# A change to a kernel

A Trainium2 kernel in raw Bass. Each change is traced through the code before it is run; then its result is given, and at the end why.

## The inputs

From the reference program:

~~~python
D_MODEL = 1024
BATCH = 1
SEQ = 256
DEPTH = 2
HEAD_DIM = 64
MOBA_HEADS = 8
SB_HEADS = 8
MOBA_WIDTH = MOBA_HEADS * HEAD_DIM
SB_WIDTH = SB_HEADS * HEAD_DIM
ATTN_IN = 3 * (MOBA_WIDTH + SB_WIDTH)
ATTN_OUT = MOBA_WIDTH + SB_WIDTH
MOBA_BLOCK = 256
MOBA_TOPK = 3
MOBA_Q_CHUNK = 32
SB_Q_BLOCK = 128
ROPE_THETA = 500000.0
ROPE_DIMS = HEAD_DIM // 4
GDN_HEADS = 8
GDN_HEAD_DIM = 128
GDN_WIDTH = GDN_HEADS * GDN_HEAD_DIM
GDN_IN = 4 * GDN_WIDTH + 2 * GDN_HEADS
GDN_CONV = 4
GDN_CHUNK = 64
FFN_HIDDEN = -(-8 * D_MODEL // (3 * 256)) * 256
N_EVEN = (DEPTH + 1) // 2
N_ODD = DEPTH // 2
EPS = 1e-6
CTX_LEN = 256
GRID_W = 64
D_FF = 2816
N_MOD = 9
D_MIX = 1024
F_GROUPS = 4
F_GROUP_DIM = 64
F_W = F_GROUPS * F_GROUP_DIM
CONV_HEADS = 4
CONV_HEAD_DIM = 64
CONV_W = CONV_HEADS * CONV_HEAD_DIM
CONV_K = 3
MLA_HEADS = 8
QK_NOPE = 64
QK_ROPE = 32
V_DIM = 64
Q_LORA = 384
KV_LORA = 256
MLA_OUT = MLA_HEADS * V_DIM
ROPE_BASE = 10000.0
AXIS_ROPE = QK_ROPE // 2
Q_BLOCK = 128
def setup_inputs(seed=0):
    out = dict(first_inputs(seed))
    for name, value in second_inputs(seed + 1).items():
        if name != "x":
            out[name + "_2"] = value
    return out
def setup_inputs(seed=0):
    import zlib
    import numpy as np
    out = dict(_drawn_inputs(seed))
    spreads = {}
    factors = {'norm_mix_g': 2.749,
     'gdn_norm_g': 4.95,
     'ctx_2': 3.817,
     'ffn1_norm_2': 8.0,
     'mix_norm_2': 5.676,
     'q_norm_2': 38.927,
     'kv_norm_2': 41.057,
     'ffn2_norm_2': 42.153,
     'final_norm_2': 8.129}
    for name, (base, spread) in spreads.items():
        noise = np.random.default_rng([zlib.crc32(name.encode()), seed]).standard_normal(out[name].shape)
        drawn = base * np.exp(spread * noise) if base else spread * noise
        out[name] = jnp.asarray(drawn.astype(out[name].dtype))
    for name, factor in factors.items():
        out[name] = (out[name] * factor).astype(out[name].dtype)
    return out
~~~

## The kernel

This version passes the check below. Parts that the changes do not touch are left out, as marked.

~~~python
from contextlib import ExitStack
import numpy as np
import concourse.bass as bass
from concourse import mybir
F32 = mybir.dt.float32
F32R = mybir.dt.float32r
I32 = mybir.dt.int32
ACT = mybir.ActivationFunctionType
ALU = mybir.AluOpType
AX_X = mybir.AxisListType.X
P = 128
D = 1024
KD = D // P
# ... lines 14 to 23 left out
MLA_SCALE = float(MLA_QK) ** -0.5
F_DIM = 64
ROPE_THETA = 500000.0
MOD1, MOD2 = 6, 9
RING = 4
AHEAD = 3
# ... lines 30 to 36 stand in the diff
def constants():
    p = np.arange(P)[:, None]
    f = np.arange(P)[None, :]
    c = {}
    c["ident"] = (p == f) * 1.0
    c["ones"] = np.ones((P, P))
# ... lines 43 to 90 left out
    at, cols = {}, []
    for name, a in c.items():
        at[name] = (sum(x.shape[1] for x in cols), a.shape[1])
# ... lines 94 to 96 left out
VECTOR_TILES = (
    (("ada_b", 96), ("c", 8), ("c_2", 8), ("c_ctx_2", 8)),
    (("b_mod_2", 72), ("norm_mix_g", 16), ("norm_ffn_g", 16), ("final_norm_g", 8), ("gdn_norm_g", 1)),
    (("b_mod_2'", 72), ("ffn1_norm_2", 16), ("mix_norm_2", 16), ("ffn2_norm_2", 16), ("final_norm_2", 8)),
# ... lines 101 to 103 left out
    at = {}
    for n, rows in enumerate(VECTOR_TILES):
# ... lines 106 to 127 left out
    st = [("setup",), ("modulation", "first", 0, FIRST_UNITS)]
# ... lines 129 to 156 left out
    for layer in range(2):
# ... lines 158 to 175 left out
def number(stages):
    g = h_blocks = a_blocks = units = norms = subs = silus = sqs = ssqs = 0
    slot_dmas = [0] * RING
    tiles = []
    conv = 0
    for i, s in enumerate(stages):
        if isinstance(s, Linear):
# ... lines 183 to 189 left out
            for j in range(s.n):
# ... lines 191 to 193 left out
                tiles.append((s, j))
# ... lines 195 to 209 left out
        elif s[0] == "modulation":
# ... lines 211 to 235 left out
    return tiles
def build(nc, dram, out, stages):
    tiles = number(stages)
    table, const_at = constants()
    vec_at = vector_columns()
    with ExitStack() as stack:
        def sb(name, shape, dt=F32):
            return stack.enter_context(nc.sbuf_tensor(name, shape, dt))
        def sem(name):
            return stack.enter_context(nc.semaphore(name))
        SLOT = KD * P
        raw = sb("raw", [P, RING, SLOT])
        w_hi = sb("w_hi", [P, RING, SLOT], F32R)
        w_lo = sb("w_lo", [P, RING, SLOT], F32R)
        x = sb("x", [P, KD, 2 * T])
        h_hi = sb("h_hi", [P, KD, 2 * T], F32R)
        h_lo = sb("h_lo", [P, KD, 2 * T], F32R)
        ada_raw = sb("ada_raw", [P, 2, 2, HALF])
        ada_acc = sb("ada_acc", [P, 2, HALF])
        mod1 = sb("mod1", [P, 2 * MOD1 * KD])
        mod2 = sb("mod2", [P, 2, 2 * MOD2 * KD])
# ... lines 257 to 262 stand in the diff
        rstd = sb("rstd", [P, 2 * T])
        tmp = sb("tmp", [P, 4, T])
        heads_c = sb("heads_c", [P, 2, HEADS])
        base = nc.sbuf_base
        limit = nc.sbuf_usable_end
        def at(name, kib, shape, dt=F32):
            offset = (base + 63) // 64 * 64 + int(kib * 1024)
            size = int(np.prod(shape[1:])) * 4
            assert offset + size <= limit, (name, offset + size - limit)
            return nc.alloc_sbuf_tensor_at(name, shape, dt, offset=offset)
        a_hi = at("a_hi", 0, [P, KD, 2 * T], F32R)
        a_lo = at("a_lo", 16, [P, KD, 2 * T], F32R)
        silu_g = at("silu_g", 32, [P, 2, 2 * T])
        a_f = at("a_f", 36, [P, 2, 2 * T])
        x_in = at("x_in", 0, [P, 2, D])
        ctx_in = at("ctx_in", 8, [P, 2, D])
# ... lines 279 to 285 stand in the diff
        v_tok = at("v_tok", 33, [P, NT, D])
        sc = at("sc", 41, [P, 2, 3 * P])
        scn = at("scn", 44, [P, 2, 3 * P])
        pr = at("pr", 47, [P, 2, 3 * P])
        pt = at("pt", 50, [P, 2, 3 * P])
# ... lines 291 to 324 left out
        p2 = at("p2", 28, [P, 2, 2, 2 * T])
        pt2 = at("pt2", 36, [P, 2, 4, T])
        stat2 = at("stat2", 44, [P, 16, 8])
        ps = stack.enter_context(nc.psum_tensor("ps", [P, 8, 2 * T], F32))
        def const(name, k=None):
# ... lines 330 to 336 stand in the diff
        s_vecT = sem("vectors_transposed")
        s_vec = sem("vector_columns_ready")
        s_zero = sem("vector_rows_cleared")
        s_cond = sem("conditions_ready")
        s_xT = sem("input_block_transposed")
        s_xcopy = sem("input_block_copied")
        s_ang = sem("angles_ready")
        s_rope = sem("rope_tables_ready")
        s_raw = [sem(f"raw_tile_loaded_{k}") for k in range(RING)]
        s_hi = sem("tile_hi_written")
        s_lo = sem("tile_lo_written")
        s_tile = sem("tile_multiplied")
        s_evac = sem("tile_result_taken")
        s_ada_in = [sem(f"modulation_rows_loaded_{k}") for k in range(2)]
        s_ada_use = sem("modulation_rows_used")
        s_ada_T = sem("modulation_sums_transposed")
        s_mod = sem("modulation_columns_written")
        s_silu = sem("silu_done")
        s_ahi = sem("hidden_hi_written")
        s_alo = sem("hidden_lo_written")
        s_sq = sem("residual_squared")
        s_ssq = sem("square_sums_ready")
        s_ssT = sem("square_sums_over_partitions")
        s_rstd = sem("rstd_ready")
        s_nt = sem("normed_block_ready")
        s_nhi = sem("normed_block_hi_written")
        s_h = sem("h_block_written")
        s_conv = sem("conv_tap_added")
        s_outT = sem("output_block_transposed")
        s_outc = sem("output_copied")
        s_out = sem("output_stored")
        act_chain, dve_chain = sem("scalar_step"), sem("vector_step")
        done = {}
        def event(name):
            if name not in done:
                done[name] = sem(name)
            return done[name]
        def w_rows(lin):
            name, layer = lin.weight
            r = dram[name][layer][lin.row0:lin.row0 + lin.kt * P, :]
# ... lines 377 to 393 left out
        def spread(a, n):
            return a.unsqueeze(1).to_broadcast([P, n, a.shape[-1]])
        def tiles_before(st):
            i = next(n for n, s in enumerate(stages) if s is st)
            return sum(s.n for s in stages[:i] if isinstance(s, Linear))
# ... lines 399 to 419 left out
        def attention_tensor(pe, st):
            mm, tr = nc.tensor.matmul, nc.tensor.transpose
            pe.wait_ge(s_evac, tiles_before(st))
            pe.wait_ge(s_mod, units_before(st))
# ... lines 424 to 482 left out
        def attention_scalar(act, st):
            for m in range(4):
                act.wait_ge(event("values_turned"), m + 1)
                dst = v_tok[:, :, 2 * m * P:(2 * m + 2) * P].rearrange("p t (i n) -> p i t n", i=2)
                nc.scalar.copy(dst, ps[:, 4 + m, :].rearrange("p (i t n) -> p i t n", i=2, t=NT)).then_inc(event("v_tok_written"), 1)
# ... lines 488 to 498 left out
            def out_weights(u):
                if u < 8:
                    act.wait_ge(event("middle"), u + 1)
                    nc.scalar.copy(pt[:, u % 2], ps[:, 2 + u % 2, 0:3 * P]).then_inc(event("weights_out"), 1)
# ... lines 503 to 505 left out
            for i in range(18):
# ... lines 507 to 510 left out
                if i >= 3 and i % 2:
                    b = (i - 3) // 2
                    act.wait_ge(event("pair_attended"), b + 1)
                    nc.scalar.copy(h_hi[:, b, 0:T], ps[:, 4 + b % 2, 0:T]).then_inc(event("att_hi"), 1)
# ... lines 515 to 574 left out
        def delta_tensor(pe, st):
            mm, tr = nc.tensor.matmul, nc.tensor.transpose
            pe.wait_ge(s_silu, delta_silus(st))
            pe.wait_ge(s_mod, units_before(st))
# ... lines 579 to 673 left out
        def delta_scalar(act, st):
            A = nc.scalar.activation
            act.wait_ge(s_silu, delta_silus(st))
            act.wait_ge(event("ab_copied"), 1)
            A(gates[:, 3], gates[:, 1], ACT.Sigmoid).then_inc(event("beta_ready"), 1)
# ... lines 679 to 681 left out
            A(gates[:, 2], gates[:, 2], ACT.Ln, bias=1.0).then_inc(event("gate_logs"), 1)
            for j in range(8):
                if j >= 2:
                    act.wait_ge(event("qk_sums"), j - 1)
                A(sq[:, j % 2], blk(2 * j, 2), ACT.Square).then_inc(event("qk_squared"), 1)
# ... lines 687 to 689 left out
            for j in range(8):
                act.wait_ge(event("qk_logs"), j + 1)
                A(qk_r[:, j], qk_r[:, j], ACT.Exp, scale=-0.5).then_inc(event("qk_rstd"), 1)
            act.wait_ge(event("g_cumulated"), 1)
            A(gates[:, 2], gates[:, 1], ACT.Exp)
            A(gates[:, 4], gates[:, 0], ACT.Exp).then_inc(event("gate_exps"), 1)
            for G in range(2):
                for s, gr in ((0, 2 * G), (1, 2 * G + 1)):
                    act.wait_ge(event("decay_logs"), gr + 1)
                    A(q_g[:, s], ps[:, 4 * s, :].rearrange("p (i c n) -> p i c n", i=2, c=2)[:, :, 1, :], ACT.Exp)
                    A(d_e[s], d_c[s], ACT.Exp).then_inc(event("decays"), 1)
                for level in range(7):
                    for s in range(2):
# ... lines 703 to 706 left out
                        nc.scalar.copy(inv_t[:, s], ps[:, s, :].rearrange("p (m n) -> p m n", m=4)).then_inc(event("merge_bx_copied"), 1)
                groups = ((0, 2 * G), (1, 2 * G + 1))
                for s, gr in groups:
                    act.wait_ge(event("delta_out"), gr + 1)
                    A(o_sq[:, s], ps[:, 4 * s, :], ACT.Square).then_inc(event("delta_squared"), 1)
# ... lines 712 to 715 left out
                for s, gr in groups:
                    A(rstd_of(s), rstd_of(s), ACT.Exp, scale=-0.5).then_inc(event("delta_rstd"), 1)
                for s, gr in groups:
                    act.wait_ge(event("delta_gated"), gr + 1)
                    nc.scalar.copy(h_hi[:, 2 * gr:2 * gr + 2, 0:T], o_sq[:, s].rearrange("p (b n) -> p b n", b=2)).then_inc(event("delta_hi"), 1)
# ... lines 721 to 725 left out
        def delta_vector(dve, st):
# ... lines 727 to 743 left out
            flat = lambda n: gates[:, n].rearrange("p c h -> p (c h)")
            link(dve, V.tensor_copy(flat(0), ps[:, 1, 0:16]), "dve")
            V.tensor_tensor(flat(1), ps[:, 1, 16:32], flat(0), ALU.subtract).then_inc(event("g_cumulated"), 1)
# ... lines 747 to 842 left out
        def mixer_tensor(pe, st):
            mm = nc.tensor.matmul
            layer, n_s = st[1], 2 - st[1]
            pe.wait_ge(s_evac, tiles_before(st))
            pe.wait_ge(s_mod, units_before(st))
# ... lines 848 to 875 left out
        def mixer_scalar(act, st):
            layer, n_s = st[1], 2 - st[1]
            b, nb = 4 * mixer_base(st), 2 * mixer_base(st)
            act.wait_ge(s_evac, tiles_before(st))
            def fourier_out(i):
                f, c = i % 2, i // 2
                act.wait_ge(event("fourier_done"), b + i + 1)
                nc.scalar.copy(h_hi[:, f, cols(c)], ps[:, 2 + i % 2, 0:T]).then_inc(event("mixed_hi"), 1)
            for i in range(2 * n_s):
# ... lines 885 to 887 left out
                nc.scalar.copy(fm[:, i % 2], ps[:, i % 2, :].rearrange("p (t n) -> p t n", t=NT)).then_inc(event("fourier_copied"), 1)
# ... lines 889 to 898 left out
            for i in range(2):
                lb = lat_base(st)
                for k, (blk_, dst, c) in enumerate(latent_parts(n_s)[i]):
                    n = lb + (0 if i == 0 else 4) + k
                    act.wait_ge(event("latent_scaled"), n + 1)
                    nc.scalar.copy(lat_hi[:, dst, cols(c)], tmp[:, n % 4]).then_inc(event("latent_hi"), 1)
            for f in range(2):
                act.wait_ge(event("conv_mixed"), nb + f + 1)
                nc.scalar.copy(h_hi[:, 2 + f, 0:n_s * T], cv[:, f, 0:n_s * T]).then_inc(event("conv_hi"), 1)
# ... lines 908 to 912 left out
        def mixer_vector(dve, st):
            V = nc.vector
            layer, n_s = st[1], 2 - st[1]
# ... lines 916 to 976 left out
        def mla_tensor(pe, st):
            mm, tr = nc.tensor.matmul, nc.tensor.transpose
# ... lines 979 to 1031 left out
        def mla_scalar(act, st):
            units, b0, L = mla_units(st), mla_base(st), mixer_base(st)
            for h in range(HEADS):
                act.wait_ge(event("v2_turned"), 8 * L + h + 1)
                v = ps[:, 4 + h % 2, :].rearrange("p (t n) -> p t n", t=4)[:, :, DH:P]
                nc.scalar.copy(v_tok2[:, :, h * DH:(h + 1) * DH], v).then_inc(event("v_tok2_written"), 1)
                nc.scalar.copy(kv[DH:MLA_QK, h, :], proj2[DH:MLA_QK, 13, :]).then_inc(event("keys_whole"), 1)
# ... lines 1039 to 1046 left out
            for i in range(n + 2):
                if i < n:
                    exps(i)
                if 1 <= i < n + 1:
                    nk = units[i - 1][3]
                    act.wait_ge(event("mla_turned"), b0 + i)
                    nc.scalar.copy(pt2[:, (i - 1) % 2, 0:nk // P, 0:P], ps[:, 4, 0:nk].rearrange("p (k n) -> p k n", n=P)).then_inc(event("mla_copied_act"), 1)
                if i >= 3 and i % 2:
                    b = (i - 3) // 2
                    act.wait_ge(event("mla_pair"), b0 // 2 + b + 1)
                    nc.scalar.copy(h_hi[:, 4 + b % 4, cols(b // 4)], ps[:, 6 + b % 2, 0:T]).then_inc(event("mla_hi"), 1)
# ... lines 1058 to 1098 left out
        def lat_blocks(lin):
            i = next(n for n, s in enumerate(stages) if s is lin)
            total = 0
            for s in stages[:i]:
                if not isinstance(s, Linear) and s[0] == "mixer":
                    total += 4 + 3 * (1 if s[1] else 2)
            return total
        block = stack.enter_context(nc.Block())
# ... lines 1107 to 1129 stand in the diff
                sp.dma_start(heads_c[:, 0, :], dram["gdn_a_log"].to_broadcast([P, HEADS])).then_inc(s_rest, 16)
                sp.dma_start(heads_c[:, 1, :], dram["gdn_dt_bias"].to_broadcast([P, HEADS])).then_inc(s_rest, 16)
            def load(lin, j, b):
                g = lin.g0 + (j if b is None else BODY * b + j)
                first = lin.g0 + j
                slot = first % RING
                if not (isinstance(g, int) and g < RING):
                    sp.wait_ge(s_lo, g - RING + 1)
                rows = w_rows(lin)
                dst = raw[:, slot, 0:lin.kt * P].rearrange("p (k n) -> p k n", k=lin.kt)
                for to, col, n in lin.pieces(j, b):
                    src = rows[:, :, bass.ds(col, n)]
                    sp.dma_start(dst[:, :, to:to + n], src).then_inc(s_raw[slot], 16)
            def unit_pair(ada, k, u):
                which, first, unit0 = ada
                name, per = ("ada_w", 2 * MOD1) if which == "first" else ("w_mod_2", 2 * MOD2)
# ... lines 1146 to 1169 stand in the diff
                ada = (st.ada[0], st.ada[1], st.unit0) if st.ada else None
                for j in range(BODY if st.loads is None else st.n):
                    if st.g0 + j >= FIRST_UNITS:
                        load(st, j, None)
                    if pending and j < BODY:
                        unit_pair(pending[0], j, pending[1])
                pending = None
                if st.loads is None:
                    with_unit = min(hosted + 1, st.bodies)
                    over_bodies(sp, st, with_unit, lambda b: [(load(st, k, b), unit_pair(ada, k, b + (st.unit0 - 1))) for k in range(BODY)], 1)
                    over_bodies(sp, st, st.bodies, lambda b: [load(st, k, b) for k in range(BODY)], max(with_unit, 1))
                if hosted and hosted == st.bodies:
                    pending = (ada, st.unit0 + hosted - 1)
            for k in range(BODY if pending else 0):
                unit_pair(pending[0], k, pending[1])
            if any(not isinstance(s, Linear) and s[0] == "norm" and s[1] == "final" for s in stages):
                sp.wait_ge(s_outc, 2)
            sp.dma_start(out[0].rearrange("(t p) d -> p t d", p=P), y_out[:]).then_inc(s_out, 16)
            sp.wait_ge(s_out, 16)
        @block.gpsimd
        def _(pool):
            for st in stages:
                if isinstance(st, Linear):
# ... lines 1193 to 1207 left out
        def _(pe):
            mm, tr = nc.tensor.matmul, nc.tensor.transpose
            def tile(lin, j, b, h_waits):
                g = lin.g0 + (j if b is None else BODY * b + j)
# ... lines 1212 to 1214 left out
                src = lin.more.get("source", "h")
                s0 = lin.more.get("source0", 0)
                hi, lo = {"h": (h_hi, h_lo), "a": (a_hi, a_lo), "lat": (lat_hi, lat_lo)}[src]
                pe.wait_ge(s_lo, g + 1)
                if not (isinstance(g, int) and g < RING):
# ... lines 1220 to 1227 left out
            def unit_sums(lin_ada, unit0, b):
                dual = lin_ada[0] == "second"
                pe.wait_ge(s_ada_use, KD * (unit0 + b + 1))
                if not (isinstance(b, int) and unit0 + b == 0):
                    pe.wait_ge(s_mod, unit0 + b)
                for c in range(2 if dual else 1):
# ... lines 1234 to 1239 stand in the diff
            def waits(lin):
                src = lin.more.get("source", "h")
                if src == "a":
                    return lambda k: (s_alo, lin.a0 - lin.kt + k + 1)
                if src == "lat":
                    total = lat_blocks(lin)
                    return lambda k: (event("lat_written"), total)
                i = next(n for n, s in enumerate(stages) if s is lin)
                prev = stages[i - 1]
                if not isinstance(prev, Linear) and prev[0] == "norm":
# ... lines 1250 to 1252 left out
            def linear(lin):
                w = waits(lin)
                hosted, before = lin.ada[2] if lin.ada else 0, carried(lin)
                def body(b, first=None):
                    for k in range(BODY):
                        if isinstance(b, int):
                            tile(lin, BODY * b + k, None, first if k == 0 else None)
                        else:
                            tile(lin, k, b, None)
                        if k == 0 and not isinstance(b, int):
                            if hosted:
                                unit_sums(lin.ada, lin.unit0 - 1, b)
                        elif k == 0 and 1 <= b <= hosted:
                            unit_sums(lin.ada, lin.unit0 - 1, b)
                        elif k == 0 and b == 0 and before:
                            unit_sums(before.ada, lin.unit0 - 1, 0)
                if lin.loads is None:
# ... lines 1270 to 1275 left out
                    if hosted == lin.bodies and not carries(lin):
                        unit_sums(lin.ada, lin.unit0, hosted - 1)
                else:
                    for j in range(lin.n):
                        tile(lin, j, None, w if j == 0 else None)
            for st in stages:
# ... lines 1282 to 1291 stand in the diff
                            pe.wait_ge(s_xcopy, k - 3)
                        for t in range(2):
# ... lines 1294 to 1305 stand in the diff
                        norm_sums(st[3], at_["ssq"])
                    if st[1] == "final":
                        for k in range(KD):
                            pe.wait_ge(s_nt, at_["subs"] + k + 1)
                            if k >= 4:
                                pe.wait_ge(s_outc, 1)
                            for t in range(2):
                                last = tr(ps[:, 2 * (k // 4) + t, (k % 4) * P:(k % 4 + 1) * P], x[:, k, t * P:(t + 1) * P], ident)
# ... lines 1314 to 1323 left out
        def tile_of(g):
            return tiles[g] if g < len(tiles) else None
        def steps_of(eng, lin, ahead, epilogue, split, after_body, last_of_body=None):
            def straight(j):
                nxt = tile_of(lin.g0 + j + ahead)
                if nxt:
                    split(nxt[0], nxt[1], None)
                k, b = j % BODY, j // BODY
# ... lines 1332 to 1336 left out
                if last_of_body is not None and k == BODY - 1:
                    last_of_body(lin, b)
            loops = lin.bodies - 1 if lin.loads is None and lin.bodies >= 3 else 0
            def body(b):
                for k in range(BODY):
                    split(lin, k + ahead, b)
# ... lines 1343 to 1347 left out
            if loops:
                for j in range(BODY):
                    straight(j)
                over_bodies(eng, lin, loops, body, 1)
            for j in range(loops * BODY, lin.n):
                straight(j)
        def split_index(lin, j, b):
            g = lin.g0 + (j if b is None else BODY * b + j)
            return g, (lin.g0 + j) % RING
        def raw_count(lin, j, b):
            if b is None:
                return 16 * lin.dmas[j]
            return 16 * (lin.dmas[j % BODY] + j // BODY) + 16 * b
        @block.scalar
        def _(act):
            A = nc.scalar.activation
            def split(lin, j, b):
                g, slot = split_index(lin, j, b)
                n = lin.kt * P
                act.wait_ge(s_raw[slot], raw_count(lin, j, b))
                if not (isinstance(g, int) and g < RING):
                    act.wait_ge(s_tile, g - RING + 1)
                nc.scalar.copy(w_hi[:, slot, 0:n], raw[:, slot, 0:n]).then_inc(s_hi, 1)
            def epilogue(lin, j, b):
                g, slot = split_index(lin, j, b)
                n = lin.tokens
                act.wait_ge(s_hi, g + AHEAD + 2 if b is not None else min(g + AHEAD + 2, len(tiles)))
                if lin.kind == "swiglu":
                    if j % 2 == 0:
                        act.wait_ge(s_tile, g + 1)
                        A(silu_g[:, (j // 2) % 2, 0:n], ps[:, slot, 0:n], ACT.Silu).then_inc(s_silu, 1)
                    else:
                        act.wait_ge(s_evac, g + 1)
                        blk_ = j // 2 if b is None else 2 * b + j // 2
                        dst = a_hi[:, blk_, 0:n] if isinstance(blk_, int) else \
                            a_hi[:].rearrange("p k n -> p (k n)")[:, bass.ds(b * (4 * T) + (j // 2) * 2 * T, n)]
                        nc.scalar.copy(dst, a_f[:, (j // 2) % 2, 0:n]).then_inc(s_ahi, 1)
                elif lin.kind == "project":
                    act.wait_ge(s_tile, g + 1)
                    dst = proj[:, j * T:(j + 1) * T] if b is None else proj[:, bass.ds(b * (BODY * T) + j * T, T)]
                    nc.scalar.copy(dst, ps[:, slot, 0:n]).then_inc(s_evac, 1)
                elif lin.kind in ("delta_in", "delta_gate"):
                    act.wait_ge(s_evac, g + 1)
                    t0 = (0 if lin.kind == "delta_in" else 24) + j
                    dst = proj[:, t0 * T:(t0 + 1) * T] if b is None else proj[:, bass.ds(b * (BODY * T) + t0 * T, T)]
                    f = ACT.Silu if t0 < 32 else ACT.Copy
                    A(dst, y_conv[:, j % 2], f).then_inc(s_silu, 1)
                elif lin.kind == "residual" and lin.more["last"]:
                    act.wait_ge(s_evac, g + 1)
                    A(sq[:, j % 2, 0:n], x[:, j, 0:n], ACT.Square).then_inc(s_sq, 1)
            for st in stages:
# ... lines 1399 to 1408 stand in the diff
                        act.wait_ge(s_xcopy, k + 1)
# ... lines 1410 to 1415 stand in the diff
                    mode, which, tokens, a0 = st[1:]
                    act.wait_ge(s_ssT, a0["n"] + 1)
                    link(act, A(rstd[:, 0:tokens], ps[:, NORM_BANK, 0:tokens], ACT.Ln, scale=1.0 / D, bias=const("eps")), "act")
                    A(rstd[:, 0:tokens], rstd[:, 0:tokens], ACT.Exp, scale=-0.5).then_inc(s_rstd, 1)
                    if mode == "mod":
                        i = a0["subs"]
                        for k in range(KD):
                            for c in streams(tokens):
                                act.wait_ge(s_nt, i + 1)
                                A(h_hi[:, k, cols(c)], tmp[:, i % 4], ACT.Identity, bias=coef[:, c, 1, k:k + 1]).then_inc(s_nhi, 1)
                                i += 1
                        if a0["n"] == 0:
                            act.wait_ge(s_ang, 1)
                            A(rope[:, 1, :], ang[:, 0, :], ACT.Sin).then_inc(s_rope, 1)
                            A(rope[:, 0, :], ang[:, 1, :], ACT.Sin, scale=-1.0, bias=const("half_pi")).then_inc(s_rope, 1)
                    if mode == "replace":
                        for k in range(KD):
# ... lines 1433 to 1435 left out
                            A(sq[:, k % 2, 0:T], x[:, k, 0:T], ACT.Square).then_inc(s_sq, 1)
# ... lines 1437 to 1445 left out
        def _(dve):
            V = nc.vector
            def split(lin, j, b):
                g, slot = split_index(lin, j, b)
                n = lin.kt * P
                dve.wait_ge(s_hi, g + 1)
                V.tensor_tensor(w_lo[:, slot, 0:n], raw[:, slot, 0:n], w_hi[:, slot, 0:n].bitcast(F32), ALU.subtract).then_inc(s_lo, 1)
            def mod_columns(which, c, u, n, b=None):
                t = mod1[:] if which == "first" else mod2[:, c]
                return t[:, 4 * u:4 * u + n] if b is None else t[:, bass.ds(b * 4 + 4 * u, n)]
# ... lines 1456 to 1468 stand in the diff
                    row = 2 * k + i
                    for c in range(2 if dual else 1):
                        col = (c + 1 if dual else 0) * KD + row
                        if row:
                            if c == 0:
                                dve.wait_ge(s_ada_use, total * KD + row)
                            last = V.scalar_tensor_tensor(out=ada_acc[:, c], in0=rows[:, i], scalar=cond[:, col:col + 1],
                                                          in1=ada_acc[:, c], op0=ALU.mult, op1=ALU.add)
                        else:
                            last = V.tensor_scalar(ada_acc[:, c], rows[:, i], cond[:, col:col + 1], None, ALU.mult)
                    last.then_inc(s_ada_use, 1)
            def ada_sum(which, first, u_run, b):
                dual = which == "second"
                dve.wait_ge(s_ada_T, u_run + b + 1)
                for c in range(2 if dual else 1):
                    dst = mod_columns(which, c, first, 4, b)
                    last = V.tensor_reduce(dst, ps[:, ADA_A + c, :].rearrange("p (q n) -> p q n", q=4), AX_X, ALU.add)
                last.then_inc(s_mod, 1)
            def after_body(lin, k, b):
                hosted = lin.ada[2] if lin.ada else 0
                known = isinstance(b, int)
                if k == 0:
                    if known and b == 0:
                        before = carried(lin)
                        if before:
                            ada_sum(before.ada[0], before.ada[1] + before.ada[2] - 1, lin.unit0 - 1, 0)
                    elif hosted and (not known or b <= hosted):
                        ada_sum(lin.ada[0], lin.ada[1] - 1, lin.unit0 - 1, b)
                if hosted and (not known or b < hosted):
                    ada_rows(lin.ada[0], k, lin.unit0, b)
            def last_of_body(lin, b):
                if lin.ada and b == lin.bodies - 1 and b < lin.ada[2] and not carries(lin):
                    ada_sum(lin.ada[0], lin.ada[1], lin.unit0, b)
            def angles():
                dve.wait_ge(s_rest, 64)
                link(dve, V.tensor_copy(ang[:, 2, :], pos_i[:]), "dve")
                link(dve, V.tensor_scalar(ang[:, 0, :], ang[:, 2, :], const("freq"), None, ALU.mult), "dve")
                magic = 12582912.0
                link(dve, V.tensor_scalar(ang[:, 1, :], ang[:, 0, :], 1.0 / (2 * np.pi), magic, ALU.mult, ALU.add), "dve")
                link(dve, V.tensor_scalar(ang[:, 1, :], ang[:, 1, :], magic, None, ALU.subtract), "dve")
                c1 = 6.28125
                c2 = float(np.float32(np.round((2 * np.pi - c1) * 2 ** 19) / 2 ** 19))
                c3 = float(np.float32(2 * np.pi - c1 - c2))
                for cc_ in (c1, c2, c3):
                    link(dve, V.scalar_tensor_tensor(out=ang[:, 0, :], in0=ang[:, 1, :], scalar=-cc_, in1=ang[:, 0, :], op0=ALU.mult, op1=ALU.add), "dve")
                link(dve, V.tensor_scalar(ang[:, 0, :], ang[:, 0, :], 3.1415925, -3.1415925, ALU.min, ALU.max), "dve")
                link(dve, V.tensor_scalar(ang[:, 2, :], ang[:, 0, :], -1.0, None, ALU.mult), "dve")
                V.tensor_tensor(ang[:, 1, :], ang[:, 0, :], ang[:, 2, :], ALU.max).then_inc(s_ang, 1)
            def hidden_lo(lin, q, b):
                n, pair = lin.tokens, q if b is None else 2 * b + q
                dve.wait_ge(s_ahi, lin.a0 + pair + 1)
# ... lines 1520 to 1525 left out
            def epilogue(lin, j, b):
# ... lines 1527 to 1530 left out
                dve.wait_ge(s_lo, g + AHEAD + 1 if b is not None else min(g + AHEAD + 1, len(tiles)))
# ... lines 1532 to 1545 left out
                if kind in ("delta_in", "delta_gate"):
# ... lines 1547 to 1553 left out
                    c0 = vec_at["gdn_conv_w"]
                    step = lin.conv0 + 3 * (j if b is None else BODY * b + j)
                    for d in range(4):
                        col = c0 + 24 * (3 - d) + j
                        w = vec[:, col:col + 1] if b is None else vec[:, bass.ds(b * BODY + col, 1)]
# ... lines 1559 to 1564 left out
                elif kind == "residual":
                    which, layer = lin.more["gate"]
# ... lines 1567 to 1589 left out
            def gates_of(lin):
                which, layer = lin.more["gate"]
                stack_, _, i, factor = NORMS[which]
                dve.wait_ge(s_mod, lin.unit0 - (1 if carried(lin) else 0))
                for c in streams(lin.tokens):
                    m, bias = modulation(stack_, layer, i + 2, c)
# ... lines 1596 to 1601 left out
            def modulation(stack_, layer, i, c):
                if stack_ == "first":
                    return mod1[:, (MOD1 * layer + i) * KD:(MOD1 * layer + i + 1) * KD], \
                        vec[:, vec_at["ada_b"] + (MOD1 * layer + i) * KD:][:, 0:KD]
                a = vec_at["b_mod_2'" if layer else "b_mod_2"] + i * KD
                return mod2[:, c, (MOD2 * layer + i) * KD:(MOD2 * layer + i + 1) * KD], vec[:, a:a + KD]
            for st in stages:
                if isinstance(st, Linear):
                    if st.kind == "residual":
                        if st.more["first"]:
                            gates_of(st)
                        if st.more["last"]:
                            def epi(lin, j, b):
                                epilogue(lin, j, b)
                                if j:
                                    squares(lin, j - 1)
                            steps_of(dve, st, AHEAD, epi, split, after_body, last_of_body)
                            squares(st, KD - 1)
# ... lines 1620 to 1638 stand in the diff
                        name, layer = which
                        stack_, gain, i, _ = NORMS[name]
                        dve.wait_ge(s_mod, units_before(st))
                        for c in streams(tokens):
                            m, bias = modulation(stack_, layer, i + 1, c)
                            V.tensor_tensor(coef[:, c, 3], m, bias, ALU.add)
                            m, bias = modulation(stack_, layer, i, c)
                            link(dve, V.tensor_tensor(coef[:, c, 1], m, bias, ALU.add), "dve")
                            g = vec_at[gain] + KD * layer
                            link(dve, V.scalar_tensor_tensor(out=coef[:, c, 0], in0=coef[:, c, 3], scalar=1.0, in1=vec[:, g:g + KD],
                                                             op0=ALU.add, op1=ALU.mult), "dve")
                    dve.wait_ge(s_rstd, a0["n"] + 1)
                    if mode == "mod":
                        parts = [(k, c) for k in range(KD) for c in streams(tokens)]
                        i0 = a0["subs"]
# ... lines 1654 to 1658 left out
                        for m, (k, c) in enumerate(parts):
                            if m >= 4:
                                dve.wait_ge(s_h, a0["h"] + m - 3)
                            V.scalar_tensor_tensor(out=tmp[:, (i0 + m) % 4], in0=x[:, k, cols(c)], scalar=coef[:, c, 0, k:k + 1],
                                                   in1=rstd[:, cols(c)], op0=ALU.mult, op1=ALU.mult).then_inc(s_nt, 1)
                            if m >= 2:
# ... lines 1665 to 1670 stand in the diff
                            dve.wait_ge(s_sq, a0["sq"] + k + 1)
                            if k == 0:
                                last = V.tensor_copy(ssq[:, 0:T], sq[:, 0, 0:T])
                            else:
                                last = V.tensor_tensor(ssq[:, 0:T], ssq[:, 0:T], sq[:, k % 2, 0:T], ALU.add)
                            if k == KD - 1:
# ... lines 1677 to 1680 left out
                        for k in range(KD):
                            V.scalar_tensor_tensor(out=x[:, k, 0:T], in0=x[:, k, 0:T], scalar=vec[:, g + k:g + k + 1], in1=rstd[:, 0:T],
# ... lines 1683 to 1686 left out
                    else:
                        g = vec_at["final_norm_2"]
                        for k in range(KD):
                            V.scalar_tensor_tensor(out=x[:, k, 0:T], in0=x[:, k, 0:T], scalar=vec[:, g + k:g + k + 1], in1=rstd[:, 0:T],
# ... lines 1691 to 1704 left out
_INS = ["x", "c", "positions", "ada_w", "ada_b", "norm_mix_g", "norm_ffn_g", "attn_w_in", "attn_w_out", "gdn_w_in",
        "gdn_conv_w", "gdn_a_log", "gdn_dt_bias", "gdn_norm_g", "gdn_w_out", "ffn_w_in", "ffn_w_out",
        "final_norm_g", "c_2", "ctx_2", "c_ctx_2", "w_mod_2", "b_mod_2", "ffn1_norm_2", "ffn1_w_in_2", "ffn1_w_out_2",
        "mix_norm_2", "w_in_2", "conv_w_2", "q_norm_2", "w_uq_2", "kv_norm_2", "w_ukv_2", "w_out_2", "ffn2_norm_2",
        "ffn2_w_in_2", "ffn2_w_out_2", "final_norm_2"]
def kernel(**inputs):
# ... lines 1711 to 1713 left out
    arrays["constants"] = constants()[0]
    nc = bacc.Bacc("TRN2", target_bir_lowering=False, num_devices=1)
    dram = {name: nc.dram_tensor(f"in_{name}", list(a.shape), mybir.dt.from_np(a.dtype), kind="ExternalInput").ap()
            for name, a in arrays.items()}
    out = nc.dram_tensor("out", [1, T, D], F32, kind="ExternalOutput").ap()
    build(nc, dram, out, plan())
    r = run_bass_kernel_spmd(nc, [{f"in_{name}": a for name, a in arrays.items()}], core_ids=[0])
    return r.results[0]["out"]
~~~

## The check

Each version is built for the chip and then run in the instruction-level simulator with its race detector on. The run must end, and the outputs must be finite and agree with the reference within bounds. A version can fail by a data race, a semaphore race, a deadlock, NaN or inf, wrong values, a read of memory that it has not written, or a refusal by the build. The simulator fills memory that was never written with NaN and refuses most reads of bytes that still belong to an earlier tile.

## Change 1, to the kernel above

~~~diff
--- before.py
+++ after.py
@@ -30,7 +30,7 @@
 BODY = 4
 X_BANKS = (1, 2, 3, 6)
 FIRST_UNITS = 4
-FIRST = 8
+FIRST = 4
 HALF = 512
 ADA_A, NORM_BANK = 4, 7
 FFN_PARTS = ((0, 8), (8, 8), (16, 6))
@@ -257,6 +257,7 @@
         consts = sb("consts", [P, table.shape[1]])
         vec = sb("vec", [P, 4 * P])
         cond = sb("cond", [P, 3 * KD])
+        cond_wide = sb("cond_wide", [P, KD, 32])
         coef = sb("coef", [P, 2, 4, KD])
         ssq = sb("ssq", [P, 2 * T])
         sq = sb("sq", [P, 2, 2 * T])
@@ -279,7 +280,7 @@
         vec_in = at("vec_in", 16, [P, 4, P])
         pos_i = at("pos_i", 18, [P, T], I32)
         ang = at("ang", 19, [P, 3, T])
-        ada_first = at("ada_first", 22, [P, FIRST, 2, HALF])
+        ada_first = at("ada_first", 22, [P, FIRST, FIRST_UNITS * HALF])
         y_out = at("y_out", 0, [P, 2, D])
         proj = at("proj", 0, [P, 33 * T])
         rope = at("rope", 60, [P, 2, T])
@@ -330,7 +331,8 @@
             a, n = const_at[name]
             return consts[:, a:a + n] if k is None else consts[:, a + k * T:a + (k + 1) * T]
         ident, ones = const("ident"), const("ones")
-        s_in = sem("vectors_and_unit_matrices_loaded")
+        s_in0 = sem("conditions_and_unit_matrices_loaded")
+        s_in = sem("vectors_loaded")
         s_xin = sem("streams_loaded")
         s_rest = sem("tables_loaded")
         s_first = [sem(f"first_modulation_rows_loaded_{k}") for k in range(FIRST)]
@@ -1107,23 +1109,12 @@
         @block.sync
         def _(sp):
             head = const_at["upto"][0]
-            sp.dma_start(consts[:, 0:head], dram["constants"][:, 0:head]).then_inc(s_in, 16)
-            sp.wait_ge(s_zero, 1)
-            for t, rows in enumerate(VECTOR_TILES):
-                r = 0
-                for name, k in rows:
-                    if name.startswith("b_mod_2"):
-                        layer = 1 if name.endswith("'") else 0
-                        src = dram["b_mod_2"][layer:layer + 1]
-                    else:
-                        src = dram[name]
-                    rank = len(src.shape)
-                    letters = "abc"[:rank]
-                    flat = src.rearrange(" ".join(letters) + " -> (" + " ".join(letters) + ")") if rank > 1 else src
-                    sp.dma_start(vec_in[r:r + k, t, :], flat.rearrange("(r q) -> r q", q=P)).then_inc(s_in, 16)
-                    r += k
-            sp.dma_start(x_in[:], dram["x"][0].rearrange("(t p) d -> p t d", p=P)).then_inc(s_xin, 16)
-            sp.dma_start(ctx_in[:], dram["ctx_2"][0].rearrange("(t p) d -> p t d", p=P)).then_inc(s_xin, 16)
+            sp.dma_start(consts[:, 0:head], dram["constants"][:, 0:head]).then_inc(s_in0, 16)
+            def first_rows(k):
+                if k >= FIRST:
+                    sp.wait_ge(event("first_rows_multiplied"), k - FIRST + 1)
+                src = dram["ada_w"][0][k * P:(k + 1) * P, 0:FIRST_UNITS * HALF]
+                sp.dma_start(ada_first[:, k % FIRST], src).then_inc(s_first[k % FIRST], 16)
             def load_tables():
                 sp.dma_start(consts[:, head:], dram["constants"][:, head:]).then_inc(s_rest, 16)
                 sp.dma_start(pos_i[:], dram["positions"].to_broadcast([P, T])).then_inc(s_rest, 16)
@@ -1146,24 +1137,21 @@
                 layer, column = first // per, first % per - unit0
                 w = dram[name][layer].rearrange("(k p) n -> p k n", p=P)
                 src = w[:, 2 * k:2 * k + 2, bass.ds((u + column) * HALF, HALF)]
-                if isinstance(u, int) and u < FIRST_UNITS:
-                    i = KD // 2 * u + k
-                    if i >= FIRST:
-                        sp.wait_ge(s_ada_use, 2 * (i - FIRST + 1))
-                    sp.dma_start(ada_first[:, i % FIRST], src).then_inc(s_first[i % FIRST], 16)
-                    return
                 sp.wait_ge(s_ada_use, KD * u + 2 * (k - 1))
                 sp.dma_start(ada_raw[:, k % 2], src).then_inc(s_ada_in[k % 2], 16)
             pending = None
             for st in stages:
                 if not isinstance(st, Linear) and st[0] == "modulation":
-                    for u in range(st[3]):
-                        for k in range(KD // 2):
-                            unit_pair((st[1], st[2], 0), k, u)
-                        if u == 2:
+                    for k in range(2):
+                        first_rows(k)
+                    sp.dma_start(x_in[:], dram["x"][0].rearrange("(t p) d -> p t d", p=P)).then_inc(s_xin, 16)
+                    sp.dma_start(ctx_in[:], dram["ctx_2"][0].rearrange("(t p) d -> p t d", p=P)).then_inc(s_xin, 16)
+                    for k in range(2, KD):
+                        first_rows(k)
+                    for g in range(min(BODY, len(tiles))):
+                        load(*tiles[g], None)
+                        if g == 1:
                             load_tables()
-                        if u < len(tiles) and u < BODY:
-                            load(*tiles[u], None)
                 if not isinstance(st, Linear):
                     continue
                 hosted = st.ada[2] if st.ada else 0
@@ -1234,6 +1222,12 @@
                     for q in range(4):
                         last = tr(ps[:, ADA_A + c, q * P:(q + 1) * P], ada_acc[:, c, q * P:(q + 1) * P], ident)
                 last.then_inc(s_ada_T, 1)
+            def first_products(k):
+                pe.wait_ge(s_first[k % FIRST], 16 * (k // FIRST + 1))
+                for j in range(FIRST_UNITS):
+                    last = mm(ps[32 * j:32 * j + 32, ADA_A, :], cond_wide[:, k, :], ada_first[:, k % FIRST, j * HALF:(j + 1) * HALF],
+                              start=(k == 0), stop=(k == KD - 1))
+                last.then_inc(event("first_rows_multiplied"), 1)
             def norm_sums(tokens, ready):
                 pe.wait_ge(s_ssq, ready)
                 mm(ps[:, NORM_BANK, 0:tokens], ones, ssq[:, 0:tokens], start=True, stop=True).then_inc(s_ssT, 1)
@@ -1282,10 +1276,15 @@
                 if isinstance(st, Linear):
                     linear(st)
                 elif st[0] == "setup":
-                    pe.wait_ge(s_in, 16 * (1 + sum(len(r) for r in VECTOR_TILES)))
-                    for t in range(4):
-                        last = tr(ps[:, 0, t * P:(t + 1) * P], vec_in[:, t, :], ident)
+                    pe.wait_ge(s_in0, 16 * (1 + len(VECTOR_TILES[0])))
+                    tr(ps[:, 0, 0:P], vec_in[:, 0, :], ident).then_inc(s_vecT, 1)
+                    pe.wait_ge(s_in, 16 * sum(len(r) for r in VECTOR_TILES[1:]))
+                    for t in range(1, 4):
+                        last = tr(ps[:, 5, t * P:(t + 1) * P], vec_in[:, t, :], ident)
                     last.then_inc(s_vecT, 1)
+                    pe.wait_ge(s_cond, 2)
+                    for k in range(2):
+                        first_products(k)
                     pe.wait_ge(s_xin, 32)
                     for k in range(KD):
                         if k >= 4:
@@ -1294,12 +1293,17 @@
                             tr(ps[:, X_BANKS[k % 4], t * P:(t + 1) * P], x_in[:, t, k * P:(k + 1) * P], ident)
                             last = tr(ps[:, X_BANKS[k % 4], T + t * P:T + (t + 1) * P], ctx_in[:, t, k * P:(k + 1) * P], ident)
                         last.then_inc(s_xT, 1)
-                    pe.wait_ge(s_vec, 1)
                 elif st[0] == "modulation":
-                    for b in range(st[3] - 1):
-                        unit_sums((st[1],), 0, b)
+                    for k in range(2, KD):
+                        first_products(k)
                     norm_sums(T, 1)
-                    unit_sums((st[1],), 0, st[3] - 1)
+                    pe.wait_ge(s_vec, 2)
+                    pe.wait_ge(event("first_sums_copied"), 1)
+                    for q in range(4):
+                        last = tr(ps[:, 5, q * P:(q + 1) * P], ada_acc[:, 0, q * P:(q + 1) * P], ident)
+                        if q == 0:
+                            last.then_inc(s_ada_use, KD * FIRST_UNITS)
+                    last.then_inc(s_ada_T, FIRST_UNITS)
                 elif st[0] == "norm":
                     at_ = st[4]
                     if at_["n"]:
@@ -1399,10 +1403,24 @@
                 if isinstance(st, Linear):
                     steps_of(act, st, AHEAD + 1, epilogue, split, lambda *a: None)
                 elif st[0] == "setup":
+                    act.wait_ge(s_zero, 1)
+                    for t, rows in enumerate(VECTOR_TILES):
+                        r = 0
+                        for name, k in rows:
+                            if name.startswith("b_mod_2"):
+                                layer = 1 if name.endswith("'") else 0
+                                src = dram["b_mod_2"][layer:layer + 1]
+                            else:
+                                src = dram[name]
+                            rank = len(src.shape)
+                            letters = "abc"[:rank]
+                            flat = src.rearrange(" ".join(letters) + " -> (" + " ".join(letters) + ")") if rank > 1 else src
+                            act.dma_start(vec_in[r:r + k, t, :], flat.rearrange("(r q) -> r q", q=P)).then_inc(s_in if t else s_in0, 16)
+                            r += k
                     act.wait_ge(s_vec, 1)
-                    act.wait_ge(s_in, 16 * (1 + sum(len(r) for r in VECTOR_TILES)))
                     c0 = vec_at["c"]
                     A(cond[:], vec[:, c0:c0 + 3 * KD], ACT.Silu).then_inc(s_cond, 1)
+                    A(cond_wide[:, :, 0], vec[:, c0:c0 + KD], ACT.Silu).then_inc(s_cond, 1)
                     for k in range(KD):
                         act.wait_ge(s_xT, k + 1)
                         nc.scalar.copy(x[:, k, :], ps[:, X_BANKS[k % 4], :]).then_inc(s_xcopy, 1)
@@ -1410,6 +1428,9 @@
                         if k >= 2:
                             act.wait_ge(event("input_squares_added"), k - 1)
                         A(sq[:, k % 2, :], x[:, k, :], ACT.Square).then_inc(s_sq, 1)
+                elif st[0] == "modulation":
+                    act.wait_ge(event("first_rows_multiplied"), KD)
+                    nc.scalar.copy(ada_acc[:, 0], ps[:, ADA_A, :]).then_inc(event("first_sums_copied"), 1)
                     for g in range(min(AHEAD + 1, len(tiles))):
                         split(*tile_of(g), None)
                 elif st[0] == "norm":
@@ -1456,13 +1477,8 @@
             def ada_rows(which, k, u_run, b):
                 dual = which == "second"
                 total = u_run + b
-                if isinstance(total, int) and total < FIRST_UNITS:
-                    n = KD // 2 * total + k
-                    rows = ada_first[:, n % FIRST]
-                    dve.wait_ge(s_first[n % FIRST], 16 * (n // FIRST + 1))
-                else:
-                    rows = ada_raw[:, k % 2]
-                    dve.wait_ge(s_ada_in[k % 2], (total - FIRST_UNITS) * 32 + (k // 2 + 1) * 16)
+                rows = ada_raw[:, k % 2]
+                dve.wait_ge(s_ada_in[k % 2], (total - FIRST_UNITS) * 32 + (k // 2 + 1) * 16)
                 if k == 0 and not (isinstance(total, int) and total == 0):
                     dve.wait_ge(s_mod, total)
                 for i in range(2):
@@ -1620,19 +1636,19 @@
                             continue
                     steps_of(dve, st, AHEAD, epilogue, split, after_body, last_of_body)
                 elif st[0] == "setup":
+                    V.memset(cond_wide[:], 0.0)
                     V.memset(vec_in[:], 0.0).then_inc(s_zero, 1)
                     dve.wait_ge(s_vecT, 1)
-                    V.tensor_copy(vec[:], ps[:, 0, :]).then_inc(s_vec, 1)
-                    dve.wait_ge(s_cond, 1)
+                    V.tensor_copy(vec[:, 0:P], ps[:, 0, 0:P]).then_inc(s_vec, 1)
+                    dve.wait_ge(s_vecT, 2)
+                    V.tensor_copy(vec[:, P:4 * P], ps[:, 5, P:4 * P]).then_inc(s_vec, 1)
+                    dve.wait_ge(s_cond, 2)
                 elif st[0] == "modulation":
-                    for b in range(st[3]):
-                        for k in range(4):
-                            if b == FIRST_UNITS - 1 and k == 0:
-                                angles()
-                            ada_rows(st[1], k, 0, b)
-                        if 1 <= b <= min(AHEAD, len(tiles)):
-                            split(*tile_of(b - 1), None)
-                        ada_sum(st[1], st[2], 0, b)
+                    dve.wait_ge(s_ada_T, FIRST_UNITS)
+                    V.tensor_copy(mod1[:, 0:4 * FIRST_UNITS].rearrange("p (j q) -> p j q", q=4),
+                                  ps[:, 5, :].rearrange("p (q j r) -> p j q r", q=4, r=32)[:, :, :, 0]).then_inc(s_mod, FIRST_UNITS)
+                    for g in range(min(AHEAD, len(tiles))):
+                        split(*tile_of(g), None)
                 elif st[0] == "norm":
                     mode, which, tokens, a0 = st[1:]
                     if mode == "mod":
@@ -1665,6 +1681,8 @@
                                 lo(m - 2)
                         lo(len(parts) - 2)
                         lo(len(parts) - 1)
+                        if a0["n"] == 0:
+                            angles()
                     elif mode == "replace":
                         g = vec_at["final_norm_g"]
                         def add(k):
~~~

### Trace

1. Hunks in order.
 - `FIRST` goes 8 → 4, so `s_first` has 4 semaphores. `cond_wide` [P,8,32] is added (1 KiB).
 - `ada_first` becomes [P,4,2048].
 - `s_in` splits into `s_in0` and `s_in`.
 - SP: vector loads leave. `first_rows(k)` arrives, with x/ctx after two of them. Tiles 0..3 and the tables load after all eight.
 - PE: `first_products` multiplies into bank 4. The vector transposes use banks 0 and 5. The modulation stage transposes `ada_acc` into bank 5 and adds 32 to `s_ada_use` and 4 to `s_ada_T`.
 - ACT: issues the vector DMAs, writes `cond_wide[:, :, 0]`, and copies bank 4 to `ada_acc`.
 - DVE: `ada_rows` loses its early branch, a memset is added, `vec` is copied in two parts, and one copy fills `mod1[:, 0:16]`. `angles()` moves to the end of the first norm.

2. Space. Old `ada_first` is 8·2·512·4 = 32768 bytes and new is 4·2048·4 = 32768, so 22..54 KiB holds both. `cond_wide` adds 1024 bytes and shifts `base`. The width of `consts` and part of the overlay are left out, so no total can be formed.

3. Vector loading. Does `16 * (1 + len(VECTOR_TILES[0]))` = 80 match? One constants DMA plus ada_b, c, c_2, c_ctx_2 is five DMAs at 16 each. The wait asks for the whole sum, so no mixture of partial completions from the two queues can meet it. ACT waits `s_zero`, whose increment rides on the second DVE memset. DVE is strict FIFO, so both memsets precede it. `t` of 1..3 goes to `s_in`, matching `VECTOR_TILES[1:]`.

4. Removed ACT wait on `s_in`. ACT reads constants later (`eps`). It now waits `s_vec` 1, behind `s_vecT` 1, behind `s_in0` 80, which includes the head constants. Before the change no ACT wait ahead of `eps` reached `s_rest`, so the move of `angles()` removes no order there.

5. Banks for vectors. PE writes bank 5 columns 128..511 while DVE copies bank 0. These are different banks, so there is no collision. DVE reads bank 5 only after `s_vecT` 2 and only `P:4*P`, exactly what was written. ACT reads `vec[:, 96:120]`: 96 ada_b rows, then c, c_2 and c_ctx_2, all inside the first copy of 128 columns. The second DVE copy is disjoint from it.

6. `cond_wide`: who writes it first? DVE zeros all 8·32 columns, then ACT writes column 0 of each k after `s_vec`, which is later in DVE order than the memset. PE waits `s_cond` 2, so both writes are complete. `cond` is ready too, since its increment is the first.

7. Products, k=0: wait `s_first[0]` ≥ 16, then four matmuls with K=128, M=32, N=512 fp32, outputs at partitions 0, 32, 64, 96 of bank 4. The output is one bank and the starts are legal column tiles. Does `start=(k == 0)` for j=1 wipe j=0? The Trainium skill's PSUM page puts the zero region at bank × quadrants written, and each j owns one quadrant. Between k=1 and k=2 the x transposes write banks 1, 2, 3, 6 only, so the bits of bank 4 survive. k=4 waits `s_first[0]` ≥ 32; k=7 waits `s_first[3]` ≥ 32.

8. Slot reuse. SP at k=4 waits `first_rows_multiplied` ≥ 1, and at k=7 ≥ 4. The increment is on the fourth matmul, and matmuls complete in program order, so slot 0 is no longer being read. Each slot has one DMA in flight, so its count is unambiguous.

9. Deadlock? PE does k=0,1 before `s_xin` 32. SP issues rows 0,1 and then x and ctx with no wait. SP's k=4 wait needs only product 0. k=6 needs product 2, which follows the x transposes; those need ACT's `s_xcopy`. ACT needs `input_squares_added`, whose writer is left out. ACT reaches the modulation wait for 8 products after setup; PE's `norm_sums` comes after those products. Tile loads 0..3 have g < RING and no `s_lo` wait. No cycle appears in the printed lines.

10. Values. Row 32j of bank 4 is the sum over k of silu(c)·W for columns 512j..; the other rows are zero times finite weights. ACT copies all 128 written rows to `ada_acc[:, 0]`. Transpose q puts acc[32j, 128q+n] at partition n, column 128q+32j. The view `(q j r)` with r=32 and index 0 picks 128q+32j as (j,q), destination column 4j+q. The old `ada_sum` wrote unit u, part q to 4u+q, the same place. `cond_wide[:, k]` uses c block k, as old `cond[:, row]` did with rows k·128.

11. Bank 5 reuse: PE waits `s_vec` 2, so DVE's copy is finished, and `first_sums_copied` covers both the `ada_acc` write and the bank 4 read. DVE reads bank 5 after `s_ada_T` 4, which is on the last transpose.

12. Handover to later units. Old totals after four units: `s_ada_use` 32, `s_ada_T` 4, `s_mod` 4; the new ones equal them. The first SP pair at u=4 waits 30 (k=0) and 32 (k=1); `ada_raw` has no earlier user. k=2 waits 34, needing two DVE steps. Could `s_ada_use` from PE and DVE mix? DVE increments only after `s_ada_T` 4, later than PE's 32. Does DVE overwrite `ada_acc` while q=1..3 are read? `s_ada_T` 4 closes it. `ada_rows` at total 4 waits `s_ada_in` 16, unchanged. Unit 4's transposes wait `s_ada_use` 40 and `s_mod` 4.

13. Increment sizes. Is 32 or 4 on a compute instruction legal? The Trainium skill's Key Constraints say compute semaphores go by 1, while the printed passing lines show only 1 on compute. `then_inc` takes an amount, yet no printed line shows a refusal or an acceptance; this stays a residual build risk.

14. `vec` on DVE: its second half is next read in the first norm, past DVE's `s_ada_T` wait, which PE gave after `s_vec` 2; the write has therefore completed. `mod1` is read after `s_mod` 4.

15. `angles()` moved. It waits `s_rest` 64: four DMAs issued after tile 1. ACT waits `s_ang` only after all its `s_nhi` increments, and DVE's `lo` steps need just those, so no cycle forms. `ang` (19..22 KiB) and `pos_i` lie under `proj`, but ACT writes `proj` only behind its own `s_hi` wait, met by a split copy it issues after its Sin reads of `ang`, and these reads follow `s_ang`, the end of DVE's use. Attention on PE waits `s_evac`, incremented by ACT after `s_ang`, so tail constants are covered.

16. Tile splits. ACT splits 0..3 and DVE splits 0..2 follow in the modulation stage, the same counts as before. SP then skips tiles below 4 by `st.g0 + j >= FIRST_UNITS`.

17. Weighing. No fault is established. The riskiest new access is the four-quadrant accumulation in bank 4, closed by the per-quadrant zero region and by `first_rows_multiplied` reaching 8 before the copy. The remaining doubt is the larger compute increments, the unseen Pool lines and the space margin. The forecast is a pass.

Verdict before the run: it passes the check (chance of passing: 80 in 100).

### Result

The version passed the check. It also gave the right result on a Trainium2 chip.

## Why change 1 passed

A near version deadlocked:

~~~text
DeadlockException: Deadlock detected!
simulate(): machine quiescent with 15 timeline(s) still parked — deadlock:
  Core 0: DVE waits for SP, SP waits for DVE.
  The program has branches, so an instruction said to be still to come may never run.
  Core 0: DVE is stuck at I-19065 (EventSemaphore, just before kernel.py:1492): modulation_rows_loade
~~~

From that version to this one:

~~~diff
--- before.py
+++ after.py
@@ -1302,4 +1302,6 @@
                     for q in range(4):
                         last = tr(ps[:, 5, q * P:(q + 1) * P], ada_acc[:, 0, q * P:(q + 1) * P], ident)
+                        if q == 0:
+                            last.then_inc(s_ada_use, KD * FIRST_UNITS)
                     last.then_inc(s_ada_T, FIRST_UNITS)
                 elif st[0] == "norm":
~~~

The place that breaks most easily is the handover from the first four modulation units to the loaded pairs. The removed DVE calls `ada_rows(st[1], k, 0, b)` used to raise `s_ada_use` by 8 per unit, 32 in all.

Later users still count from there. SP waits `sp.wait_ge(s_ada_use, KD * u + 2 * (k - 1))`, which is 30 for u=4, k=0. What makes up the missing count is `last.then_inc(s_ada_use, KD * FIRST_UNITS)`, on the first of PE's four transposes of `ada_acc`.

The near version lacks only that line. There `s_ada_use` is still 0 when SP asks for 30, so the first pair is never loaded. DVE then waits in `ada_rows` on `s_ada_in[0]` for 16, and only DVE's own later steps could raise `s_ada_use`.

The message shows this ring: "DVE waits for SP, SP waits for DVE", with DVE stuck on `modulation_rows_loade`. It does not print SP's semaphore; that it is `s_ada_use` follows from the code.

The deciding rule comes from the code: waits that keep their absolute thresholds need every removed increment made up. The larger increments, 32 and 4 on PE and 4 on DVE, passed the check and ran on the chip, although the Trainium skill's overview lists compute semaphores as going by 1.

The trace in hindsight. Step 12 decided it. It recounts the totals 32, 4 and 4 and SP's waits of 30, 32 and 34, and it shows that PE's 32 comes before any DVE increment. The near version fails exactly where that 32 is missing.

Step 17 names the four-quadrant accumulation in bank 4 as the riskiest access, while the near run broke at the handover of step 12.

Steps 2, 5 and 9 rest partly on left-out lines: the widths, the column map and the writer of `input_squares_added`. The result settles the space doubt of step 2, the missing writer of step 9 and the larger increments of step 13. The increments are settled for the chip too, since it gave the right result.

To carry over. When a change replaces a stage whose instructions raised a counting semaphore, add up the increments removed and check that the new path supplies the same total before the first later wait that keeps its absolute threshold.
